# A change to a kernel

A Trainium2 kernel in Tile. Each change is traced through the code before it is run; then its result is given, and at the end why.

## The inputs

From the reference program:

~~~python
D_MODEL = 1024
BATCH = 1
SEQ = 256
DEPTH = 2
N_META = 16
BLOCK = 128
PAD = BLOCK - N_META
ROPE_THETA = 10000.0
NORM_EPS = 1e-6
MASK_VALUE = -1e30
MLA_HEADS = 8
MLA_Q_LORA = 256
MLA_KV_LORA = 128
MLA_NOPE = 64
MLA_ROPE = 32
MLA_V = 64
MLA_QK = MLA_NOPE + MLA_ROPE
SB_HEADS = 8
SB_HEAD_DIM = 64
DIFF_HEADS = 4
DIFF_HEAD_DIM = 64
DIFF_V_DIM = 2 * DIFF_HEAD_DIM
N_BRANCHES = 3
MLA_OUT = MLA_HEADS * MLA_V
SB_OUT = SB_HEADS * SB_HEAD_DIM
DIFF_QK = DIFF_HEADS * 2 * DIFF_HEAD_DIM
DIFF_OUT = DIFF_HEADS * DIFF_V_DIM
BRANCH_WIDTH = MLA_OUT + SB_OUT + DIFF_OUT
D_FF = 4 * D_MODEL
IN_SIZES = (MLA_Q_LORA, MLA_KV_LORA, MLA_ROPE,
            SB_OUT, SB_OUT, SB_OUT,
            DIFF_QK, DIFF_QK, DIFF_OUT,
            N_BRANCHES * D_MODEL)
IN_COLS = sum(IN_SIZES)
MOBA_HEAD_DIM = 128
MOBA_HEADS = D_MODEL // (2 * MOBA_HEAD_DIM)
MOBA_BLOCK = 256
MOBA_TOPK = 3
MOBA_QBLOCK = 32
GLA_DV = 128
GLA_HEADS = D_MODEL // (2 * GLA_DV)
GLA_DK = GLA_DV // 2
def setup_inputs(seed=0):
    out = dict(first_inputs(seed))
    for name, value in second_inputs(seed + 1).items():
        if name != "x":
            out[name + "_2"] = value
    return out
def setup_inputs(seed=0):
    import zlib
    import numpy as np
    out = dict(_drawn_inputs(seed))
    spreads = {}
    factors = {'mla_cq_norm_g': 8.0,
     'mla_ckv_norm_g': 6.136,
     'mla_q_norm_g': 8.0,
     'mla_k_norm_g': 7.693,
     'diff_q_norm_g': 3.447,
     'diff_k_norm_g': 3.57,
     'diff_out_norm_g': 3.11,
     'gate_b': 6.011,
     'rpe_bias_2': 10.772,
     'ev_gk_b_2': 8.0,
     'ev_norm_2': 27.923,
     'od_a_log_2': 3.989,
     'od_norm_2': 34.313}
    for name, (base, spread) in spreads.items():
        noise = np.random.default_rng([zlib.crc32(name.encode()), seed]).standard_normal(out[name].shape)
        drawn = base * np.exp(spread * noise) if base else spread * noise
        out[name] = __import__('jax').numpy.asarray(drawn.astype(out[name].dtype))
    for name, factor in factors.items():
        out[name] = (out[name] * factor).astype(out[name].dtype)
    return out
~~~

## The kernel

This version passes the check below. Parts that the changes do not touch are left out, as marked.

~~~python
import math
from contextlib import ExitStack
import numpy as np
import concourse.bass as bass
import concourse.tile as tile
from concourse import mybir
F32 = mybir.dt.float32
F32R = mybir.dt.float32r
BF16 = mybir.dt.bfloat16
I32 = mybir.dt.int32
AF = mybir.ActivationFunctionType
ALU = mybir.AluOpType
AX = mybir.AxisListType
PSUM = bass.MemoryType.PSUM
MUL, ADD, SUB, MAX = ALU.mult, ALU.add, ALU.subtract, ALU.max
LNEXP, EXPTANH, SILU = "natural_log_exp_and_others", "exp_and_others", "silu_and_others"
TABLED = (AF.Exp, AF.Ln, AF.Tanh, AF.Silu)
D = 1024
KD = 8
T = 272
S = 256
NM = 16
NEG = -1e30
EPS = 1e-6
# ... lines 25 to 34 left out
def constants():
# ... lines 36 to 66 left out
    mm = np.where(kk <= q, f(0), f(NEG))
# ... lines 68 to 70 left out
    ms = np.where(np.arange(16)[:, None] < np.arange(16)[None, :], f(0), f(NEG))
# ... lines 72 to 84 left out
    sq = np.zeros((128, 10, 8), f)
    for p in range(128):
# ... lines 87 to 89 left out
        for ch in range(2):
            sq[p, 4 + ch, 4 * ch + p // 32] = 1
    c["selq"] = sq.reshape(128, 80)
# ... lines 93 to 103 left out
def constants2():
# ... lines 105 to 107 left out
    c["ident"] = np.eye(128, dtype=f)
    c["ones"] = np.ones((128, 128), f)
# ... lines 110 to 152 left out
def masks2():
# ... lines 154 to 157 left out
    c["ident"] = np.eye(128, dtype=f)
    c["ones"] = np.ones((128, 128), f)
# ... lines 160 to 163 left out
def pack(d):
    off, o = {}, 0
    for n, a in d.items():
        off[n] = (o, a.shape[1])
        o += a.shape[1]
# ... lines 169 to 176 left out
def layout2(f, o):
    def t2(a):
        return np.concatenate([colvec(a[l]) for l in range(2)], 1)
    def rows(a, r0, n):
        m = np.zeros((128, a.shape[1]), np.float32)
# ... lines 182 to 216 left out
def prep(i):
# ... lines 218 to 221 left out
    o["xT"] = tok.T.reshape(8, 128, T).transpose(1, 0, 2)
# ... lines 223 to 242 left out
    sm = []
    for l in range(2):
        qg, kg = f["mla_q_norm_g"][l], f["mla_k_norm_g"][l]
        dq, dk = f["diff_q_norm_g"][l], f["diff_k_norm_g"][l]
        lam = np.zeros((128, 4), np.float32)
        lam[:64] = f["diff_lambda"][l].T
        sm += [colvec(f["ln1_g"][l]), colvec(f["mla_cq_norm_g"][l]), colvec(f["mla_ckv_norm_g"][l]),
               np.tile(qg[:64], 2)[:, None], np.tile(qg[64:], 4)[:, None],
               np.tile(kg[:64], 2)[:, None], np.tile(kg[64:], 4)[:, None],
               np.tile(dq, 2)[:, None], np.tile(dk, 2)[:, None],
               lam, f["diff_out_norm_g"][l][:, None], colvec(f["gate_b"][l]), colvec(f["ln2_g"][l])]
    o["small"] = np.concatenate(sm, 1)
# ... lines 255 to 258 left out
SM_NAMES = [("ln1", 8), ("cqg", 2), ("ckvg", 1), ("qng", 1), ("qrg", 1), ("kng", 1), ("krg", 1), ("dqg", 1),
            ("dkg", 1), ("lam", 4), ("dog", 1), ("gb", 24), ("ln2", 8)]
SM_W = sum(n for _, n in SM_NAMES)
class Prog:
    def __init__(self, tc, ap, dbg=None):
        self.tc, self.nc, self.ap, self.dbg = tc, tc.nc, ap, dbg or {}
        self.cur_set, self.in_set = None, []
    def mm(self, out, lhsT, rhs, start=True, stop=True, **k):
        self.nc.tensor.matmul(out, lhsT=lhsT, rhs=rhs, start=start, stop=stop, skip_group_check=True, **k)
    def act(self, out, src, func, **k):
        i = self.nc.scalar.activation(out, src, func, **k).ins
        if func in TABLED and not self.tc.in_control_flow:
            if self.cur_set:
                self.after(i, self.cur_set)
            self.in_set.append(i)
# ... lines 274 to 281 left out
    def split(self, hi, lo, src):
        self.act(hi, src, AF.Copy)
        self.nc.vector.tensor_tensor(lo, src, hi.bitcast(F32), op=SUB)
    def wload(self, src, n):
        nc = self.nc
        raw = self.p_wraw.tile([128, 1024], F32, name="wraw")
        nc.sync.dma_start(out=raw[:, :n], in_=src)
        hi = self.p_whl.tile([128, 1024], F32R, name="whi")
        lo = self.p_whl.tile([128, 1024], F32R, name="wlo")
        self.split(hi[:, :n], lo[:, :n], raw[:, :n])
        return hi, lo
    def lin(self, ps, w, xh, xl, nk, first=True, last=True):
        hi, lo = w
        for k in range(nk):
            c = slice(k * 128, (k + 1) * 128)
            self.mm(ps, hi[:, c], xh(k), first and k == 0, False)
            self.mm(ps, hi[:, c], xl(k), False, False)
            self.mm(ps, lo[:, c], xh(k), False, last and k == nk - 1)
    def rsq(self, out, ps, scale, newton=False, eps=EPS):
        nc = self.nc
        n = [ps.shape[0], ps.shape[1]]
        if not newton:
            self.act(out, ps, AF.Ln, scale=scale, bias=self.eps[:n[0]])
# ... lines 305 to 312 stand in the diff
        nc.vector.tensor_tensor(v, v, y, op=MUL)
        nc.vector.tensor_scalar(v, v, -0.5, 1.5, op0=MUL, op1=ADD)
        nc.vector.tensor_tensor(out, y, v, op=MUL)
    def dump(self, name, tile_ap):
        if name in self.dbg:
            self.nc.gpsimd.dma_start(out=self.ap[name], in_=tile_ap)
    def pool(self, ctx, name, bufs, **k):
        return ctx.enter_context(self.tc.tile_pool(name=name, bufs=bufs, **k))
    def load_consts(self, pool, name, table):
# ... lines 322 to 325 left out
    def load_masks(self, pool, tmp, name, table):
        off, w = pack(table)
        raw = tmp.tile([128, 1024], F32, name="wraw")[:, :w]
        self.nc.scalar.dma_start(out=raw, in_=self.ap[name])
        t = pool.tile([128, w], BF16, name=name)
        self.nc.vector.tensor_copy(t, raw)
        return {n: t[:, o:o + w] for n, (o, w) in off.items()}
    def setup(self, ctx):
        nc, ap = self.nc, self.ap
        self.p_res = self.pool(ctx, "res", 1)
        self.eps = self.p_res.tile([128, 1], F32, name="eps")
        nc.vector.memset(self.eps, EPS)
# ... lines 338 to 345 left out
    def pools1(self, ctx):
        nc, ap = self.nc, self.ap
        P = lambda *a, **k: self.pool(ctx, *a, **k)
# ... lines 349 to 351 left out
        self.p_tmp = P("tmp", 3)
        self.p_tmp3 = P("tmp3", 3)
        self.p_one = P("one", 1)
        self.p_L = P("L", 2)
        self.p_qk = P("qk", 2)
        self.p_v = P("v", 2)
        self.p_P = P("P", 1)
        self.p_g = P("g", 3)
        self.cb = self.p_c.tile([128, D], F32, name="cb")
        nc.scalar.dma_start(out=self.cb, in_=ap["c"].broadcast_to([128, D]))
# ... lines 362 to 365 left out
        self.ps_s = P("pss", 1, space=PSUM)
        self.ps_q = P("psq", 1, space=PSUM)
        self.ps_a = P("psa", 4, space=PSUM)
        nc.sync.dma_start(out=self.xT, in_=ap["xT"])
        sm = self.p_c.tile([128, 2 * SM_W], F32, name="sm")
        nc.scalar.dma_start(out=sm, in_=ap["small"])
        self.c = self.load_consts(self.p_c, "cst", CONST)
        self.sm = []
        off = 0
        for l in range(2):
            d = {}
            for n, w in SM_NAMES:
                d[n] = sm[:, off:off + w]
                off += w
            self.sm.append(d)
        self.identb = self.p_c.tile([128, 128], BF16, name="identb")
        nc.vector.tensor_copy(self.identb, self.c["ident"])
# ... lines 383 to 404 stand in the diff
        for t in range(2):
            ps = self.ps_s.tile([128, 512], F32, name="s")
            for c in range(4):
                nc.tensor.transpose(ps[:, c * 128:(c + 1) * 128], src[:, c, t * 128:(t + 1) * 128], self.c["ident"])
            nc.vector.tensor_copy(v[:, t], ps)
        z = self.meta_bd(src, heads, dv)
        vm = self.p_v.tile([128, 512], F32, name="vm")
        ps = self.ps_s.tile([128, 512], F32, name="s")
        n = heads // groups * NM
        for c in range(4):
            g = c * groups // 4
            nc.tensor.transpose(ps[:n, c * 128:(c + 1) * 128], z[:, c, g * n:(g + 1) * n], self.c["ident"])
        nc.vector.tensor_copy(vm[:n], ps[:n])
        return v, vm
    def meta_bd(self, src, heads, dv):
        nc = self.nc
        z = self.p_one.tile([128, 4, 128], F32, name="zbd")
        nc.gpsimd.memset(z, 0.0)
        per = 128 // dv
        for h in range(heads):
            c, r = h // per, (h % per) * dv
            nc.vector.tensor_copy(z[r:r + dv, c, h * NM:(h + 1) * NM], src[r:r + dv, c, S:T])
        return z
    def block1(self, l):
        nc, c, sm = self.nc, self.c, self.sm[l]
        ap = self.ap
# ... lines 431 to 437 stand in the diff
            ps = self.ps_mm.tile([128, 512], F32, name="mm")[:, :n]
            self.lin(ps, w, lambda k: hh[:, k, :n], lambda k: hl[:, k, :n], KD)
            return ps
        def small_norm(raw, ps_list, g, n, dim):
            ss = self.ps_s.tile([128, 512], F32, name="s")[:, :n]
            m = len(ps_list)
            for j, ps in enumerate(ps_list):
                nc.vector.tensor_copy(raw[:, j, :n], ps)
# ... lines 446 to 455 stand in the diff
        cql = self.p_P.tile([128, 2, T], F32R, name="cql", tag="P1")
# ... lines 457 to 475 stand in the diff
                self.mm(q.k, c["selk"][:rows, j * 8:(j + 1) * 8], sq[:rows], False, False)
            def query(q, ps, j):
                sq = tmp3.tile([128, T], F32, name="sq")[:, :N]
                self.act(sq, ps, AF.Square)
                w = c["selq"][:, (q.sel0 + j) * 8:(q.sel0 + j + 1) * 8]
                for ti, (t0, tn) in enumerate(tiles):
                    self.mm(q.q[:tn, ti * 8:ti * 8 + 8], sq[:, t0:t0 + tn], w, False, False)
# ... lines 483 to 499 stand in the diff
            ps = self.ps_s.tile([128, 512], F32, name="s")[:, :n]
            self.mm(ps, c["r%d" % d], src)
            t = tmp3.tile([128, T], F32, name="rt", tag="f")[:, :n]
            nc.vector.tensor_tensor(t, ps, c["sin%d" % d][:, :n], op=MUL)
            if not isinstance(dst, list):
                nc.vector.tensor_tensor(dst, src, c["cos%d" % d][:, :n], op=MUL)
                nc.vector.tensor_tensor(dst, dst, t, op=ADD)
                return
# ... lines 508 to 520 stand in the diff
        for j in range(8):
            ps = self.ps_mm.tile([128, 512], F32, name="mm")[:, :T]
            self.lin(ps, (wu[0][:, j * 128:], wu[1][:, j * 128:]), lambda k: ckh[:, 0], lambda k: ckl[:, 0], 1)
            if j < 4:
                sa.key(ps, j)
                self.act(kn[:, j], ps, AF.Copy, scale=sm["kng"])
            else:
                nc.vector.tensor_copy(vA[:, j - 4], ps)
        v_a = self.transpose_v(vA, 8, 64, 2)
        qa = one.tile([96, 8, T], F32, name="qa")
        wq = [self.wload(ap["w_uq"][l][:, 3 * j:3 * j + 3].rearrange("p m k c -> p (m k c)"), 768) for j in range(2)]
        for j in range(6):
            hi, lo = wq[j // 3]
            o = (j % 3) * 256
            ps = self.ps_mm.tile([128, 512], F32, name="mm")[:, :N]
            self.lin(ps, (hi[:, o:], lo[:, o:]), lambda k: cqh[:, k, :N], lambda k: cql[:, k, :N], 2)
            sa.query(ps, j)
            if j < 4:
                for i in range(2):
                    p = slice(64 * i, 64 * i + 64)
                    self.act(qa[:64, 2 * j + i, :N], ps[p], AF.Copy, scale=sm["qng"][p])
            else:
                t = tmp3.tile([128, T], F32, name="pre", tag="f")[:, :N]
                self.act(t, ps, AF.Copy, scale=sm["qrg"])
                rope([qa[64:96, 4 * (j - 4) + i, :N] for i in range(4)], t, 32, N)
        rqa = sa.queries(96)
        spread = sa.keys(96)
        ka = one.tile([96, 8, T], F32, name="ka")
        for j in range(4):
            ps = spread(2 * j, 2)
            for i in range(2):
                p = slice(64 * i, 64 * i + 64)
                nc.vector.tensor_tensor(ka[:64, 2 * j + i], kn[p, j], ps[p], op=MUL)
        for j in range(2):
            ps = spread(4 * j, 4)
            for i in range(4):
                p = slice(32 * i, 32 * i + 32)
                nc.vector.tensor_tensor(ka[64:96, 4 * j + i], krr[p], ps[p], op=MUL)
        outh = one.tile([128, 12, T], F32R, name="outh")
        outl = one.tile([128, 12, T], F32R, name="outl")
        def softmax(rq, g, score):
            P, sums = {}, {}
            for ti, (t0, tn) in enumerate(tiles):
                rs4 = rq[:tn, ti, 4 * g:4 * g + 4]
                mx = tmp.tile([128, 4], F32, name="mx")[:tn]
                sums[ti] = s4 = tmp.tile([128, 4], F32, name="sm%d" % ti)[:tn]
                if ti == 2:
                    ps = self.ps_a.tile([128, 512], F32, name="a")[:tn, :64]
                    for h in range(4):
                        score(ps[:, h * NM:(h + 1) * NM], 4 * g + h, t0, tn, S, NM, h == 0, False)
# ... lines 571 to 577 stand in the diff
                    nc.vector.tensor_reduce(s4, e, AX.X, ADD)
                else:
                    P[ti] = self.p_P.tile([128, 4, T], F32, name="P%d" % ti)
                    k0 = 0 if ti == 0 else 128
                    for h in range(4):
                        ps = self.ps_a.tile([128, 512], F32, name="a")[:, :T]
                        score(ps[:, k0:T], 4 * g + h, t0, tn, k0, T - k0, True, False)
                        self.mm(ps[:, t0:t0 + 128], self.identb, self.mb["mcaus"], False, True)
                        nc.vector.tensor_reduce(mx[:, h:h + 1], ps[:, k0:T], AX.X, MAX, negate=True)
                        nc.vector.tensor_tensor(mx[:, h:h + 1], mx[:, h:h + 1], rs4[:, h:h + 1], op=MUL)
                        self.act(P[ti][:, h, k0:T], ps[:, k0:T], AF.Exp, bias=mx[:, h:h + 1],
                                             scale=rs4[:, h:h + 1], accum_out=s4[:, h:h + 1])
                nc.vector.reciprocal(s4, s4)
            return P, sums
        def pv(P, v, g, hg, dv):
            vt, vm = v
            hm = hg * NM
            x1 = self.p_P.tile([128, 4, 128], F32, name="pt1")
            x0 = self.p_P.tile([128, 4, 256], F32, name="pt0")
            xm = self.p_P.tile([64, T], F32, name="ptm")
            ident = c["ident"]
            ps = self.ps_a.tile([128, 512], F32, name="a")
            for j in range(hg):
                nc.tensor.transpose(ps[:, j * 128:(j + 1) * 128], P[0][:, j, 0:128], ident)
            nc.vector.tensor_copy(x1[:, :hg].rearrange("p a b -> p (a b)"), ps[:, :hg * 128])
            for i in range(hg // 2):
                ps = self.ps_a.tile([128, 512], F32, name="a")
                for j in range(4):
                    nc.tensor.transpose(ps[:, j * 128:(j + 1) * 128], P[j % 2][:, i * 2 + j // 2, 128:256], ident)
                self.act(x0[:, i * 2:i * 2 + 2].rearrange("p a b -> p (a b)"), ps, AF.Copy)
            ps = self.ps_a.tile([128, 512], F32, name="a")[:, :T]
            for ti, (t0, tn) in enumerate(tiles):
                src = P[ti][:, 0:hg] if ti == 2 else P[ti][:, 0:hg, S:T]
                m = tmp.tile([128, 64], F32, name="pmeta")[:tn, :hm]
                nc.vector.tensor_copy(m.rearrange("p (h k) -> p h k", h=hg), src)
                nc.tensor.transpose(ps[:hm, t0:t0 + tn], m, ident[:tn, :tn])
            nc.vector.tensor_copy(xm[:hm, :N], ps[:hm, :N])
            for ch in range(2 * g, 2 * g + 2):
                o = self.ps_a.tile([128, 512], F32, name="a")[:, :N]
                for h in range(hg * g, hg * g + hg):
                    if h * dv // 128 != ch:
                        continue
                    r = h * dv % 128
                    cs = slice(h * dv, (h + 1) * dv)
                    self.mm(o[r:r + dv], vm[:hm, cs], xm[:hm, :N], True, False)
                    self.mm(o[r:r + dv, 0:256], vt[:, 1, cs], x0[:, h - hg * g], False, False)
                    self.mm(o[r:r + dv, 0:128], vt[:, 0, cs], x1[:, h - hg * g], False, True)
                yield ch, o
        def attn_mla():
            def score(ps, h, t0, tn, k0, kn_, start, stop):
                self.mm(ps, qa[:, h, t0:t0 + tn], ka[:, h, k0:k0 + kn_], start, stop)
            for g in range(2):
                P, r = softmax(rqa, g, score)
                for h in range(4):
                    for ti in range(2):
                        k0 = 0 if ti == 0 else 128
                        nc.vector.tensor_scalar(P[ti][:, h, k0:T], P[ti][:, h, k0:T], r[ti][:, h:h + 1], None, op0=MUL)
                if not last:
                    nc.vector.tensor_tensor(P[2], P[2], r[2][:, :, None].to_broadcast([16, 4, NM]), op=MUL)
                for ch, o in pv(P, v_a, g, 4, 64):
                    self.split(outh[:, ch, :N], outl[:, ch, :N], o)
        def attn_diff():
            def score(ps, m, t0, tn, k0, kn_, start, stop):
                self.mm(ps, dq[:, m // 2, t0:t0 + tn], self.kpad[:, m, k0:k0 + kn_], start, stop)
            for g in range(2):
                P, r = softmax(rqd, g, score)
                for ti in range(len(tiles)):
                    tn = tiles[ti][1]
                    rr = r[ti].rearrange("p (h j) -> p h j", j=2)
                    nc.vector.tensor_scalar(rr[:, :, 1], rr[:, :, 1], nlam[:tn], None, op0=MUL)
                    k0 = 128 if ti == 1 else 0
                    k1 = NM if ti == 2 else T
                    for h in range(2):
                        w = P[ti][:, h, k0:k1]
                        a = tmp3.tile([128, T], F32, name="dw", tag="f")[:tn, k0:k1]
                        nc.vector.tensor_scalar(a, P[ti][:, 2 * h + 1, k0:k1], r[ti][:, 2 * h + 1:2 * h + 2], None, op0=MUL)
                        nc.vector.scalar_tensor_tensor(w, P[ti][:, 2 * h, k0:k1], r[ti][:, 2 * h:2 * h + 1], a, op0=MUL, op1=ADD)
                for ch, o in pv(P, v_c, g, 2, 128):
                    s2 = tmp3.tile([128, T], F32, name="sq")[:, :N]
                    self.act(s2, o, AF.Square)
                    ss = self.ps_a.tile([128, 512], F32, name="a")[:, :N]
                    self.mm(ss, c["ones"], s2)
                    rs = tmp.tile([128, T], F32, name="rs1", tag="t")[:, :N]
                    self.rsq(rs, ss, 1.0 / 128)
                    of = tmp3.tile([128, T], F32, name="hf", tag="f")[:, :N]
                    nc.vector.scalar_tensor_tensor(of, o, dog, rs, op0=MUL, op1=MUL)
                    self.split(outh[:, 8 + ch, :N], outl[:, 8 + ch, :N], of)
        attn_mla()
# ... lines 666 to 683 stand in the diff
                dst = g if b else acc[:, m, :N]
# ... lines 685 to 699 stand in the diff
            t = tmp3.tile([128, T], F32, name="pre", tag="f")
            self.act(t, ps, AF.Copy, scale=sm["dkg"])
            rope(dk[:, j], t, 64, T)
        rqd = sd.queries(64)
        spread = sd.keys(64)
        for j in range(4):
            ps = spread(2 * j, 2)
            for i in range(2):
                p = slice(64 * i, 64 * i + 64)
# ... lines 709 to 715 stand in the diff
        for j in range(2):
            nc.vector.tensor_tensor(pr[:, j:j + 1], sm["lam"][:64, 2 * j:2 * j + 1], sm["lam"][:64, 2 * j + 1:2 * j + 2], op=MUL)
        ps = self.ps_s.tile([128, 512], F32, name="s")[:, :2]
        self.mm(ps, c["ones"][:64], pr)
        le = tmp.tile([128, 2], F32, name="le")
        self.act(le, ps, AF.Exp)
        nlam = tmp.tile([128, 1], F32, name="nlam")
        nc.vector.tensor_tensor(nlam, le[:, 1:2], le[:, 0:1], op=SUB)
        nc.vector.tensor_scalar(nlam, nlam, -lam_init, None, op0=ADD)
        dog = tmp.tile([128, 1], F32, name="dog")
        nc.vector.tensor_scalar(dog, sm["dog"], 1.0 - lam_init, None, op0=MUL)
# ... lines 727 to 743 stand in the diff
        for h in range(8):
            p = slice(64 * (h % 2), 64 * (h % 2) + 64)
            nc.vector.tensor_copy(kbd[p, h // 2, h * NM:(h + 1) * NM], sk[p, h, S:T])
        zm = self.ps_q.tile([128, 512], F32, name="k")[:, :N]
        for j in range(4):
            self.mm(zm, kbd[:, j], sq[:, j, :N], j == 0, j == 3 and last)
        if not last:
            self.mm(zm[:, S:T], self.identb, self.mb["mmetaT"], False, True)
        def softplus(dst, z):
            t = self.p_L.tile([128, 384], F32, name="spt")[:z.shape[0], :z.shape[1]]
            self.act(t, z, AF.Abs)
            self.act(t, t, AF.Exp, scale=-1.0)
            self.act(t, t, AF.Ln, bias=1.0)
# ... lines 757 to 760 left out
        aT = [self.p_P.tile([128, 2, 384], F32, name="aT%d" % g, tag=tg) for g, tg in enumerate(("P0", "P1", "pt0", "aT"))]
        for h in range(8):
            j = h // 2
            z = self.ps_a.tile([128, 512], F32, name="a")[:, :384]
            self.mm(z[:, 0:128], sk[:, h, 0:128], sq[:, j, 0:128], True, False)
            self.mm(z[:, 0:128], self.identb, self.mb["mstrT"], False, False)
            self.mm(z[:, 128:384], sk[:, h, 128:256], sq[:, j, 0:256], False, False)
# ... lines 768 to 772 left out
            self.act(aT[h // 2][:, h % 2], z, AF.Exp)
# ... lines 774 to 776 left out
        am = tmp.tile([128, T], F32, name="am", tag="t")[:, :N]
        self.act(am, zm, AF.Exp)
        vt, vm = v_b
        for ch in range(4):
            o = self.ps_a.tile([128, 512], F32, name="a")[:, :N]
            for h in (2 * ch, 2 * ch + 1):
                r = 64 * (h % 2)
                cs = slice(h * 64, (h + 1) * 64)
                self.mm(o[r:r + 64], vm[:, cs], am, True, False)
                self.mm(o[r:r + 64, 0:256], vt[:, 1, cs], aT[h // 2][:, h % 2, 128:384], False, False)
                self.mm(o[r:r + 64, 0:128], vt[:, 0, cs], aT[h // 2][:, h % 2, 0:128], False, True)
            self.split(outh[:, 4 + ch, :N], outl[:, 4 + ch, :N], o)
        merge(2)
        merge(1)
        mh = one.tile([128, KD, T], F32R, name="mh", tag="ka")
        ml = one.tile([128, KD, T], F32R, name="ml", tag="hl")
        for m in range(8):
            self.act(mh[:, m, :N], acc[:, m, :N], AF.Copy, scale=-1.0)
            nc.vector.scalar_tensor_tensor(ml[:, m, :N], acc[:, m, :N], -1.0, mh[:, m, :N].bitcast(F32), op0=MUL, op1=SUB)
        for m in range(8):
            w = self.wload(ap["w_out"][l, m].rearrange("p k c -> p (k c)"), 1024)
# ... lines 798 to 815 stand in the diff
            fh = one.tile([128, 12, T], F32R, name="fh", tag="outh")
            fl = one.tile([128, 12, T], F32R, name="fl", tag="outl")
            for m in range(fn):
                w = self.wload(ap["w_ff1"][l, f0 + m].rearrange("p k c -> p (k c)"), 1024)
                ps = self.ps_mm.tile([128, 512], F32, name="mm")[:, :N]
                self.lin(ps, w, lambda k: hh[:, k, :N], lambda k: hl[:, k, :N], KD)
                rl = tmp3.tile([128, T], F32, name="rl", tag="f")[:, :N]
                self.act(rl, ps, AF.Relu)
                r2 = tmp3.tile([128, T], F32, name="hf", tag="f")[:, :N]
                nc.vector.tensor_tensor(r2, rl, rl, op=MUL)
                self.split(fh[:, m, :N], fl[:, m, :N], r2)
                next(ada, None)
            for m in range(8):
                ps = self.ps_mm.tile([128, 512], F32, name="mm")[:, :N]
# ... lines 830 to 834 left out
                f = tmp3.tile([128, T], F32, name="f2", tag="f")[:, :N]
                nc.vector.tensor_tensor(f, ps, ms, op=MUL)
                nc.gpsimd.tensor_tensor(self.xT[:, m, :N], self.xT[:, m, :N], f, op=ADD)
                next(ada, None)
        self.dump("dbg_x%d" % l, self.xT[:, :, :S])
    def ada(self, l):
        nc, m = self.nc, self.modT[l]
        for n in range(0, 48, 2):
            w = self.p_one.tile([128, 2, D], F32, name="aw", tag=("qa", "ka")[n // 2 % 2])
# ... lines 844 to 851 left out
    def pools2(self, ctx, nw):
        P = lambda *a, **k: self.pool(ctx, *a, **k)
        self.p_wraw = P("wraw", nw)
        self.p_whl = P("whl", nw)
        self.p_tmp = P("tmp", 3)
        self.p_tmp3 = P("tmp3", 3)
        self.p_one = P("one", 1)
# ... lines 859 to 864 left out
    def layer_norm(self, t, g, b):
        nc, ones = self.nc, self.c2["ones"]
        ps = self.ps_s.tile([128, 512], F32, name="s")[:, :S]
        for k in range(KD):
            self.mm(ps, ones, t[:, k], k == 0, k == KD - 1)
        ss = self.ps_s.tile([128, 512], F32, name="s")[:, :S]
        for k in range(KD):
            nc.vector.scalar_tensor_tensor(t[:, k], ps, -1.0 / D, t[:, k], op0=MUL, op1=ADD)
            sq = self.p_tmp3.tile([128, T], F32, name="sq")[:, :S]
            self.act(sq, t[:, k], AF.Square)
            self.mm(ss, ones, sq, k == 0, k == KD - 1)
        rs = self.p_tmp.tile([128, T], F32, name="lnr", tag="t")[:, :S]
        self.rsq(rs, ss, 1.0 / D, newton=True, eps=1e-5)
        for k in range(KD):
            nc.vector.scalar_tensor_tensor(t[:, k], t[:, k], g[:, k:k + 1], rs, op0=MUL, op1=MUL)
            self.act(self.x[:, k], t[:, k], AF.Identity, bias=b[:, k:k + 1])
    def halves(self):
        a, b = slice(0, 128), slice(128, 256)
        return ((a, b), (b, a)) if self.rot else ((slice(0, S), slice(0, S)),)
    def mixer_in(self, l):
        nc = self.nc
        hh = self.p_one.tile([128, KD, S], F32R, name="hh", tag="hh")
        hl = self.p_one.tile([128, KD, S], F32R, name="hl", tag="hl")
        m = self.modT[l]
        for k in range(KD):
            h = self.p_tmp3.tile([128, T], F32, name="hf", tag="f")[:, :S]
            for dst, src in self.halves():
                nc.vector.tensor_scalar(h[:, dst], self.x[:, k, src], m[:, 8 + k:9 + k], m[:, k:k + 1], op0=MUL, op1=ADD)
            self.split(hh[:, k], hl[:, k], h)
        def proj(src):
            w = self.wload(src.rearrange("p k c -> p (k c)"), 1024)
            ps = self.ps_mm.tile([128, 512], F32, name="mm")[:, :S]
            self.lin(ps, w, lambda k: hh[:, k], lambda k: hl[:, k], KD)
            return ps
        return proj
    def mixer_out(self, l, w, oh, ol, tag="res"):
        nc = self.nc
        t = self.p_one.tile([128, KD, S], F32, name="res", tag=tag)
# ... lines 903 to 907 left out
            ps = self.ps_mm.tile([128, 512], F32, name="mm")[:, :S]
# ... lines 909 to 911 left out
    def gated_norm(self, o, w, gate, oh, ol):
        nc = self.nc
        sq = self.p_tmp3.tile([128, T], F32, name="sq")[:, :S]
        self.act(sq, o, AF.Square)
        ss = self.ps_s.tile([128, 512], F32, name="s")[:, :S]
        self.mm(ss, self.c2["ones"], sq)
        rs = self.p_tmp.tile([128, T], F32, name="gnr", tag="t")[:, :S]
        self.rsq(rs, ss, 1.0 / 128)
        of = self.p_tmp3.tile([128, T], F32, name="of", tag="f")[:, :S]
        nc.vector.scalar_tensor_tensor(of, o, w, rs, op0=MUL, op1=MUL)
        nc.vector.tensor_tensor(of, of, gate, op=MUL)
        self.split(oh, ol, of)
    def mixer_even(self, l):
        nc, ap, c, sm = self.nc, self.ap, self.c2, self.sm2
        with ExitStack() as ctx:
            self.pools2(ctx, 3)
            P = lambda *a, **k: self.pool(ctx, *a, **k)
            self.ps_mm = P("psmm", 2, space=PSUM)
            self.ps_s = P("pss", 2, space=PSUM)
            self.ps_a = P("psa", 4, space=PSUM)
            one, tmp, tmp3 = self.p_one, self.p_tmp, self.p_tmp3
            p_P = P("P", 2)
            ce = self.load_consts(one, "cste", CONSTE)
            A = lambda: self.ps_a.tile([128, 512], F32, name="a")
            ident = c["ident"]
            ps = A()[:4, :384]
            self.mm(ps, sm["rpe"][:32], ce["rpeoh"][:32])
            row = tmp.tile([4, 384], F32, name="brow")
            nc.vector.tensor_tensor(row, ps, ce["rpemask"][:4], op=ADD)
            scr = P("scr", 1, space=bass.MemoryType.DRAM).tile([4, 384], F32, name="scr")
            nc.scalar.dma_start(out=scr, in_=row)
# ... lines 943 to 947 left out
            proj = self.mixer_in(l)
# ... lines 949 to 951 left out
            for j in range(4):
                self.act(silu[:, j], proj(W[20 + j]), AF.Silu)
# ... lines 954 to 959 left out
            gk = one.tile([128, 2, S], F32, name="gk")
            nc.vector.tensor_copy(glr, proj(W[24])[:16])
            for j in range(2):
                nc.vector.tensor_copy(gq[:, j], proj(W[12 + j]))
            for j in range(2):
                nc.vector.tensor_copy(gk[:, j], proj(W[14 + j]))
            def values(base):
                vT = one.tile([128, 4, S], F32, name="vT")
                v = p_P.tile([128, 2, 512], F32, name="v")
                for j in range(4):
                    self.act(vT[:, j], proj(W[base + j]), AF.Copy)
                for t in range(2):
                    ps = A()
                    for j in range(4):
                        nc.tensor.transpose(ps[:, j * 128:(j + 1) * 128], vT[:, j, t * 128:(t + 1) * 128], ident)
                    nc.vector.tensor_copy(v[:, t], ps)
                return v
            g2 = tmp.tile([128, 2, S], F32, name="g2")
            ps = A()
            for j in range(2):
                self.mm(ps[:, j * S:(j + 1) * S], sm["gkw"][:16, j * 128:(j + 1) * 128], glr)
            u = one.tile([128, 2, S], F32, name="u")
            for j in range(2):
                self.act(u[:, j], ps[:, j * S:(j + 1) * S], AF.Identity, bias=sm["gkb"][:, j:j + 1])
            self.act(g2, u, AF.Abs)
            self.act(g2, g2, AF.Exp, scale=-1.0)
            self.act(g2, g2, AF.Ln, bias=1.0)
            nc.vector.scalar_tensor_tensor(u.rearrange("p a b -> p (a b)"), u.rearrange("p a b -> p (a b)"), 0.0,
                                           g2.rearrange("p a b -> p (a b)"), op0=ALU.min, op1=SUB)
            gN = one.tile([128, 2, S], F32, name="gN")
            ps = A()
            for t in range(2):
                for j in range(2):
                    nc.tensor.transpose(ps[:, t * S + j * 128:t * S + (j + 1) * 128], u[:, j, t * 128:(t + 1) * 128], ident)
# ... lines 994 to 1002 left out
            self.act(flat(eb), bT, AF.Exp)
            self.act(flat(enb), bT, AF.Exp, scale=-1.0)
            ke = one.tile([128, 4, S], F32, name="ke")
            nc.gpsimd.memset(ke, 0.0)
            for h in range(4):
                p = slice(64 * (h % 2), 64 * (h % 2) + 64)
                nc.vector.tensor_tensor(ke[p, h], gk[p, h // 2], enb[p, h // 2], op=MUL)
            self.act(flat(enb), sT, AF.Exp)
            nc.vector.tensor_tensor(flat(gk), flat(gk), flat(enb), op=MUL)
# ... lines 1012 to 1015 left out
            for t in range(2):
                for j in range(2):
                    nc.tensor.transpose(ps[:, t * S + j * 128:t * S + (j + 1) * 128], gk[:, j, t * 128:(t + 1) * 128], ident)
# ... lines 1019 to 1021 left out
            for t in range(2):
                ps = A()
                for h in range(4):
                    ts = slice(t * 128, (t + 1) * 128)
                    self.mm(ps[:, h * 128:(h + 1) * 128], ke[:, h, ts], qe[:, h // 2, ts])
                a = one.tile([128, 4, 128], F32, name="at%d" % t)
                nc.vector.tensor_tensor(a, ps.rearrange("p (h i) -> p h i", h=4),
                                        c["cum"][:, None, :].to_broadcast([128, 4, 128]), op=MUL)
# ... lines 1030 to 1087 left out
    def mixer_odd(self, l):
        nc, ap, c, sm, mb = self.nc, self.ap, self.c2, self.sm2, self.mb2
        with ExitStack() as ctx:
            self.pools2(ctx, 3)
            P = lambda *a, **k: self.pool(ctx, *a, **k)
# ... lines 1093 to 1095 left out
            one, tmp, tmp3 = self.p_one, self.p_tmp, self.p_tmp3
            co = self.load_consts(one, "csto", CONSTO)
            A = lambda: self.ps_a.tile([128, 512], F32, name="a")
            ident = c["ident"]
            W = ap["od_in"]
            proj = self.mixer_in(l)
# ... lines 1102 to 1108 left out
            ss = self.ps_s.tile([128, 512], F32, name="s")[:16, :S]
# ... lines 1110 to 1121 left out
            for n, dst in ((0, qT), (1, kT)):
                for h in range(8):
                    conv(8 * n + h, dst[:, h])
                    sq = tmp3.tile([128, T], F32, name="sq")[:, :S]
# ... lines 1126 to 1304 left out
                    po = self.ps_mm.tile([128, 512], F32, name="mm")[:, :256]
# ... lines 1306 to 1329 left out
    def moe(self, l):
        nc, ap, c, sm, mb = self.nc, self.ap, self.c2, self.sm2, self.mb2
        ident = c["ident"]
        with ExitStack() as ctx:
            P = lambda *a, **k: self.pool(ctx, *a, **k)
# ... lines 1335 to 1341 left out
            with ExitStack() as c1:
# ... lines 1343 to 1365 left out
                hh = p1.tile([128, KD, S], F32R, name="hh")
                hl = p1.tile([128, KD, S], F32R, name="hl")
# ... lines 1368 to 1375 left out
                        ps = self.ps_mm.tile([128, 512], F32, name="mm")[:, :S]
                        self.lin(ps, w, lambda k: hh[:, k], lambda k: hl[:, k], KD)
                        pp.append(ps)
                    s = self.p_tmp3.tile([128, T], F32, name="ss", tag="f")[:, :S]
# ... lines 1380 to 1385 left out
                        ps = self.ps_mm.tile([128, 512], F32, name="mm")[:, :S]
# ... lines 1387 to 1400 left out
    def route(self, l, lg, p, A):
        nc, c, sm, mb = self.nc, self.c2, self.sm2, self.mb2
        v = nc.vector
        ident = c["ident"]
# ... lines 1405 to 1408 left out
        self.act(f2(sc), lg, AF.Tanh, scale=0.5)
# ... lines 1410 to 1418 left out
        B = [128, 2, 8, 8]
# ... lines 1420 to 1446 left out
        ps = A()[:, :128]
# ... lines 1448 to 1451 left out
        v.scalar_tensor_tensor(f2(pp), ps, 1.0, f2(M), op0=ADD, op1=MUL)
        ps, pw = A()[:64, :S], A()[:64, :S]
# ... lines 1454 to 1461 left out
        ps = A()[:64, :2]
# ... lines 1463 to 1470 left out
        ps = A()[:64, :2]
# ... lines 1472 to 1480 left out
        ps = A()[:, :2 * NX]
# ... lines 1482 to 1485 left out
        ps = A()
# ... lines 1487 to 1491 left out
        ps = A()[:1, :32]
# ... lines 1493 to 1498 left out
    def experts(self, l, R, acc, hNh, hNl, p_w, Q):
        nc, ap, c = self.nc, self.ap, self.c2
        ident, identb = c["ident"], self.identb2
# ... lines 1502 to 1510 left out
        def gather(col, n):
            Dm = p_d.tile([128, 2, 4, 64], F32R, name="D")[:, :, :n]
            B = [128, 2, n, 64]
# ... lines 1514 to 1597 left out
    def run(self):
        nc, ap = self.nc, self.ap
        with ExitStack() as ctx:
            self.setup(ctx)
            self.xT = self.p_res.tile([128, KD, T], F32, name="xT")
# ... lines 1603 to 1643 left out
~~~

## The check

Each version is built for the chip and then run in the instruction-level simulator with its race detector on. The run must end, and the outputs must be finite and agree with the reference within bounds. A version can fail by a data race, a semaphore race, a deadlock, NaN or inf, wrong values, a read of memory that it has not written, or a refusal by the build. The simulator fills memory that was never written with NaN and refuses most reads of bytes that still belong to an earlier tile. Tile gives a tile its slot at its first write; tiles of one tag take their slots in the order in which the code first writes them, while other ready work may be reordered; a deadlock over slots is found when the kernel is built.

## Change 1, to the kernel above

~~~diff
--- before.py
+++ after.py
@@ -305,8 +305,14 @@
             self.act(out, out, AF.Exp, scale=-0.5)
             return
         v = self.p_tmp.tile([128, T], F32, name="rs_v", tag="t")[:n[0], :n[1]]
-        y = self.p_tmp.tile([128, T], F32, name="rs_y", tag="t")[:n[0], :n[1]]
-        nc.vector.tensor_scalar(v, ps, scale, eps, op0=MUL, op1=ADD)
+        if isinstance(eps, float):
+            nc.vector.tensor_scalar(v, ps, scale, eps, op0=MUL, op1=ADD)
+        else:
+            nc.vector.scalar_tensor_tensor(v, ps, scale, eps, op0=MUL, op1=ADD)
+        self.rsqrt(out, v)
+    def rsqrt(self, out, v):
+        nc = self.nc
+        y = self.p_tmp.tile([128, T], F32, name="rs_y", tag="t")[:v.shape[0], :v.shape[1]]
         self.act(y, v, AF.Ln)
         self.act(y, y, AF.Exp, scale=-0.5)
         nc.vector.tensor_tensor(v, v, y, op=MUL)
@@ -383,22 +389,22 @@
         self.mb = self.load_masks(self.p_c, self.p_wraw, "masks", MASKS)
         self.kpad = self.p_c.tile([128, 8, T], F32, name="kpad")
         nc.gpsimd.memset(self.kpad, 0.0)
-    def norm_in(self, g, N):
-        nc = self.nc
+    def scaled(self, g, N):
+        nc, one = self.nc, self.p_one
+        hh = one.tile([128, KD, T], F32R, name="hh")
+        hl = one.tile([128, KD, T], F32R, name="hl")
         ss = self.ps_s.tile([128, 512], F32, name="s")[:, :N]
+        for k in range(KD):
+            x, gk = self.xT[:, k, :N], g[:, k:k + 1]
+            self.act(hh[:, k, :N], x, AF.Copy, scale=gk)
+            nc.vector.scalar_tensor_tensor(hl[:, k, :N], x, gk, hh[:, k, :N].bitcast(F32), op0=MUL, op1=SUB)
         for k in range(KD):
             sq = self.p_tmp3.tile([128, T], F32, name="sq")[:, :N]
             self.act(sq, self.xT[:, k, :N], AF.Square)
             self.mm(ss, self.c["ones"], sq, k == 0, k == KD - 1)
-        rs = self.p_one.tile([128, T], F32, name="rs")[:, :N]
-        self.rsq(rs, ss, 1.0 / D, newton=True)
-        hh = self.p_one.tile([128, KD, T], F32R, name="hh")
-        hl = self.p_one.tile([128, KD, T], F32R, name="hl")
-        for k in range(KD):
-            h = self.p_tmp3.tile([128, T], F32, name="hf", tag="f")[:, :N]
-            nc.vector.scalar_tensor_tensor(h, self.xT[:, k, :N], g[:, k:k + 1], rs, op0=MUL, op1=MUL)
-            self.split(hh[:, k, :N], hl[:, k, :N], h)
-        return hh, hl
+        ms = one.tile([128, T], F32, name="ms")[:, :N]
+        nc.vector.tensor_scalar(ms, ss, 1.0 / D, EPS, op0=MUL, op1=ADD)
+        return hh, hl, ms
     def transpose_v(self, src, heads, dv, groups):
         nc = self.nc
         v = self.p_v.tile([128, 2, 512], F32, name="v")
@@ -431,7 +437,18 @@
         last = l == 1
         N = S if last else T
         one, tmp, tmp3 = self.p_one, self.p_tmp, self.p_tmp3
-        hh, hl = self.norm_in(sm["ln1"], T)
+        hh, hl, ms = self.scaled(sm["ln1"], T)
+        epv = one.tile([128, T], F32, name="epv")
+        nc.vector.tensor_scalar(epv, ms, EPS, None, op0=MUL)
+        rs = one.tile([128, T], F32, name="rs")
+        self.rsqrt(rs, ms)
+        ps = self.ps_s.tile([128, 512], F32, name="s")[:, :4]
+        nc.vector.memset(ps, 1.0)
+        for ti, t0 in enumerate((0, 128, 256)):
+            tn = min(128, T - t0)
+            self.mm(ps[:tn, ti:ti + 1], epv[:1, t0:t0 + tn], c["ones"][:1, :1])
+        ept = one.tile([128, 4], F32, name="ept")
+        nc.vector.tensor_copy(ept, ps)
         first = {"cq": 0, "ckv": 2, "kr": 3, "dq": 4, "dk": 8, "sbq": 12, "sbk": 16, "sbv": 20, "dv": 24, "g": 28}
         def proj(what, j, n):
             w = self.wload(ap["w_in"][l, first[what] + j].rearrange("p k c -> p (k c)"), 1024)
@@ -446,10 +463,10 @@
                 sq = tmp3.tile([128, T], F32, name="sq")[:, :n]
                 self.act(sq, ps, AF.Square)
                 self.mm(ss, c["ones"], sq, j == 0, j == m - 1)
-            rs = tmp.tile([128, T], F32, name="rs1", tag="t")[:, :n]
-            self.rsq(rs, ss, 1.0 / dim, newton=True)
+            r = tmp.tile([128, T], F32, name="rs1", tag="t")[:, :n]
+            self.rsq(r, ss, 1.0 / dim, newton=True, eps=epv[:, :n])
             for j in range(m):
-                nc.vector.scalar_tensor_tensor(raw[:, j, :n], raw[:, j, :n], g[:, j:j + 1], rs, op0=MUL, op1=MUL)
+                nc.vector.scalar_tensor_tensor(raw[:, j, :n], raw[:, j, :n], g[:, j:j + 1], r, op0=MUL, op1=MUL)
             return raw
         cq = self.p_P.tile([128, 2, T], F32, name="cq", tag="pt0")
         cqh = self.p_P.tile([128, 2, T], F32R, name="cqh", tag="P0")
@@ -457,19 +474,19 @@
         small_norm(cq, [proj("cq", 0, N), proj("cq", 1, N)], sm["cqg"], N, 256)
         self.split(cqh[:, :, :N], cql[:, :, :N], cq[:, :, :N])
         ckv = self.p_P.tile([128, 1, T], F32, name="ckv", tag="pt1")
-        ckh = self.p_P.tile([128, 1, T], F32R, name="ckh", tag="aT")
-        ckl = self.p_P.tile([128, 1, T], F32R, name="ckl", tag="ptm")
+        ck = self.p_P.tile([128, 2, T], F32R, name="ck", tag="aT")
+        ckh, ckl = ck[:, 0:1], ck[:, 1:2]
         small_norm(ckv, [proj("ckv", 0, T)], sm["ckvg"], T, 128)
         self.split(ckh, ckl, ckv)
         tiles = [(0, 128), (128, 128)] + ([] if last else [(256, 16)])
         class Sums:
-            def __init__(q, sel0):
-                q.ps = self.ps_q.tile([128, 512], F32, name="k")
-                q.k = q.ps[:8, :T]
-                q.q = q.ps[:, 400:424]
-                nc.vector.memset(q.k, 0.0)
-                nc.vector.memset(q.q, 0.0)
+            def __init__(q, bank, sel0, row, scaled):
+                q.row = slice(row, row + 8)
+                q.k = bank[q.row, :T]
+                q.q = bank[:, 400 + 24 * (row > 0):424 + 24 * (row > 0)]
                 q.sel0 = sel0
+                B = [128, 3, 8]
+                q.eps = (ept[:, :3, None].to_broadcast(B), epv[q.row]) if scaled else (EPS, EPS)
             def key(q, ps, j, rows=128):
                 sq = tmp3.tile([128, T], F32, name="sq")
                 self.act(sq[:rows], ps[:rows], AF.Square)
@@ -483,17 +500,23 @@
             def queries(q, dim):
                 o = one.tile([128, 3, 8], F32, name="rq%d" % q.sel0)
                 f = o.rearrange("p a b -> p (a b)")
-                self.rsq(f, q.q, 1.0 / dim, newton=True)
+                v = tmp.tile([128, 3, 8], F32, name="qv")
+                s3 = q.q.rearrange("p (a b) -> p a b", a=3)
+                if q.row.start:
+                    nc.vector.scalar_tensor_tensor(v, s3, 1.0 / dim, q.eps[0], op0=MUL, op1=ADD)
+                else:
+                    nc.vector.tensor_scalar(v, s3, 1.0 / dim, EPS, op0=MUL, op1=ADD)
+                self.rsqrt(f, v.rearrange("p a b -> p (a b)"))
                 nc.vector.tensor_scalar(f, f, dim ** -0.5, None, op0=MUL)
                 return o
             def keys(q, dim):
-                rk = tmp.tile([8, T], F32, name="rk", tag="t")
-                self.rsq(rk, q.k, 1.0 / dim, newton=True)
+                rk = tmp.tile([40, T], F32, name="rk", tag="t")[q.row]
+                self.rsq(rk, q.k, 1.0 / dim, newton=True, eps=q.eps[1])
                 def spread(h, n):
                     ps = self.ps_s.tile([128, 512], F32, name="s")[:, :T]
                     w = 128 // n
                     for i in range(n):
-                        self.mm(ps[w * i:w * i + w], c["ident"][:8, h + i:h + i + 1].to_broadcast([8, w]), rk)
+                        self.mm(ps[w * i:w * i + w], c["ident"][q.row, q.row.start + h + i:q.row.start + h + i + 1].to_broadcast([8, w]), rk)
                     return ps
                 return spread
         def rope(dst, src, d, n):
@@ -508,13 +531,24 @@
             nc.vector.tensor_tensor(src, src, c["cos%d" % d][:, :n], op=MUL)
             for i, o in enumerate(dst):
                 nc.vector.tensor_tensor(o, src[32 * i:32 * i + 32], t[32 * i:32 * i + 32], op=ADD)
-        krr = self.p_P.tile([128, T], F32, name="krr", tag="dk")
-        sa = Sums(0)
-        ps = proj("kr", 0, T)
-        sa.key(ps, 4, 32)
+        krr = self.p_P.tile([128, T], F32, name="krr", tag="ptm")
+        bank = self.ps_q.tile([128, 512], F32, name="k")
+        nc.vector.memset(bank[:40, :T], 0.0)
+        nc.vector.memset(bank[:, 400:448], 0.0)
+        sa = Sums(bank, 0, 0, False)
+        sd = Sums(bank, 6, 32, True)
         t = tmp3.tile([128, T], F32, name="pre", tag="f")
-        self.act(t, ps, AF.Copy, scale=sm["krg"])
+        nc.vector.tensor_tensor(t, proj("kr", 0, T), rs, op=MUL)
+        sa.key(t, 4, 32)
+        nc.vector.tensor_scalar(t, t, sm["krg"], None, op0=MUL)
         rope(krr, t, 32, T)
+        dq = self.p_qk.tile([128, 4, T], F32, name="dq", tag="q")
+        for j in range(4):
+            ps = proj("dq", j, N)
+            sd.query(ps, j)
+            t = tmp3.tile([128, T], F32, name="pre", tag="f")[:, :N]
+            nc.vector.tensor_scalar(t, ps, sm["dqg"], None, op0=MUL)
+            rope(dq[:, j, :N], t, 64, N)
         kn = self.p_P.tile([128, 4, T], F32, name="kn", tag="pt0")
         vA = one.tile([128, 4, T], F32, name="vT")
         wu = self.wload(ap["w_ukv"][l], 1024)
@@ -571,7 +605,7 @@
                     self.mm(ps, self.identb[:tn, :tn], self.mb["mmeta"][:tn], False, True)
                     p3 = ps.rearrange("p (h k) -> p h k", h=4)
                     nc.vector.tensor_reduce(mx, p3, AX.X, MAX)
-                    e = P[ti] = tmp.tile([16, 4, NM], F32, name="P2")
+                    e = P[ti] = self.p_P.tile([16, 4, NM], F32, name="P2")
                     nc.vector.tensor_tensor(e, p3, mx[:, :, None].to_broadcast([tn, 4, NM]), op=SUB)
                     nc.vector.tensor_tensor(e, e, rs4[:, :, None].to_broadcast([tn, 4, NM]), op=MUL)
                     self.act(e, e, AF.Exp)
@@ -666,18 +700,23 @@
         ngb = tmp.tile([128, 24], F32, name="ngb")
         nc.vector.tensor_scalar(ngb, sm["gb"], -1.0, None, op0=MUL)
         acc = one.tile([128, KD, T], F32, name="acc", tag="qa")
+        def gate(b, m):
+            g = self.p_g.tile([128, T], F32, name="g")[:, :N]
+            nc.vector.tensor_tensor(g, proj("g", 3 * m + b, N), rs[:, :N], op=MUL)
+            self.act(g, g, AF.Exp, bias=ngb[:, 8 * b + m:8 * b + m + 1], scale=-1.0)
+            nc.vector.tensor_scalar(g, g, 3e38, 1.0, op0=ALU.min, op1=ADD)
+            y = self.p_g.tile([128, T], F32, name="y")[:, :N]
+            self.act(y, g, AF.Ln)
+            self.act(y, y, AF.Exp, scale=-1.0)
+            nc.vector.tensor_tensor(g, g, y, op=MUL)
+            nc.vector.scalar_tensor_tensor(g, g, 2.0, y, op0=SUB, op1=MUL)
+            return g
         def merge(b):
+            g1 = gate(b, 0)
             for m in range(8):
                 if m % 2 == 0:
                     w = self.wload(ap["w_branch"][l, b, m // 2].rearrange("p m k c -> p (m k c)"), 1024)
-                g = self.p_g.tile([128, T], F32, name="g")[:, :N]
-                self.act(g, proj("g", 3 * m + b, N), AF.Exp, bias=ngb[:, 8 * b + m:8 * b + m + 1], scale=-1.0)
-                nc.vector.tensor_scalar(g, g, 3e38, 1.0, op0=ALU.min, op1=ADD)
-                y = self.p_g.tile([128, T], F32, name="y")[:, :N]
-                self.act(y, g, AF.Ln)
-                self.act(y, y, AF.Exp, scale=-1.0)
-                nc.vector.tensor_tensor(g, g, y, op=MUL)
-                nc.vector.scalar_tensor_tensor(g, g, 2.0, y, op0=SUB, op1=MUL)
+                g, g1 = g1, gate(b, m + 1) if m < 7 else None
                 o = 512 * (m % 2)
                 ps = self.ps_mm.tile([128, 512], F32, name="mm")[:, :N]
                 self.lin(ps, (w[0][:, o:], w[1][:, o:]), lambda k: outh[:, 4 * b + k, :N], lambda k: outl[:, 4 * b + k, :N], 4)
@@ -685,15 +724,7 @@
                 nc.vector.tensor_tensor(dst, g, ps, op=MUL)
                 if b:
                     nc.gpsimd.tensor_tensor(acc[:, m, :N], acc[:, m, :N], g, op=ADD)
-        dq = self.p_qk.tile([128, 4, T], F32, name="dq", tag="q")
         dk = self.p_P.tile([128, 4, T], F32, name="dk", tag="dk")
-        sd = Sums(6)
-        for j in range(4):
-            ps = proj("dq", j, N)
-            sd.query(ps, j)
-            t = tmp3.tile([128, T], F32, name="pre", tag="f")[:, :N]
-            nc.vector.tensor_scalar(t, ps, sm["dqg"], None, op0=MUL)
-            rope(dq[:, j, :N], t, 64, N)
         for j in range(4):
             ps = proj("dk", j, T)
             sd.key(ps, j)
@@ -709,7 +740,7 @@
                 nc.vector.tensor_tensor(self.kpad[p, 2 * j + i], dk[p, j], ps[p], op=MUL)
         vC = one.tile([128, 4, T], F32, name="vT")
         for j in range(4):
-            self.act(vC[:, j], proj("dv", j, T), AF.Copy)
+            nc.vector.tensor_tensor(vC[:, j], proj("dv", j, T), rs, op=MUL)
         v_c = self.transpose_v(vC, 4, 128, 2)
         lam_init = 0.8 - 0.6 * math.exp(-0.3 * l)
         pr = tmp.tile([64, 2], F32, name="lp")
@@ -727,17 +758,17 @@
         attn_diff()
         sq = self.p_qk.tile([128, 4, T], F32, name="sbq", tag="q")
         for j in range(4):
-            self.act(sq[:, j, :N], proj("sbq", j, N), AF.Copy, scale=0.125)
+            nc.vector.scalar_tensor_tensor(sq[:, j, :N], proj("sbq", j, N), 0.125, rs[:, :N], op0=MUL, op1=MUL)
         vB = one.tile([128, 4, T], F32, name="vT")
         for j in range(4):
-            self.act(vB[:, j], proj("sbv", j, T), AF.Copy)
+            nc.vector.tensor_tensor(vB[:, j], proj("sbv", j, T), rs, op=MUL)
         v_b = self.transpose_v(vB, 8, 64, 1)
         merge(0)
         for j in range(4):
             ps = proj("sbk", j, T)
             for i in range(2):
                 p = slice(64 * i, 64 * i + 64)
-                nc.vector.tensor_copy(self.kpad[p, 2 * j + i], ps[p])
+                nc.vector.tensor_tensor(self.kpad[p, 2 * j + i], ps[p], rs[p], op=MUL)
         sk = self.kpad
         kbd = self.p_one.tile([128, 4, 128], F32, name="zbd")
         nc.gpsimd.memset(kbd, 0.0)
@@ -798,18 +829,7 @@
             ps = self.ps_mm.tile([128, 512], F32, name="mm")[:, :N]
             self.lin(ps, w, lambda k: mh[:, k, :N], lambda k: ml[:, k, :N], KD)
             nc.vector.tensor_tensor(self.xT[:, m, :N], self.xT[:, m, :N], ps, op=ADD)
-        hh = one.tile([128, KD, T], F32R, name="hh")
-        hl = one.tile([128, KD, T], F32R, name="hl")
-        ss = self.ps_s.tile([128, 512], F32, name="s")[:, :N]
-        for k in range(KD):
-            x, g = self.xT[:, k, :N], sm["ln2"][:, k:k + 1]
-            self.act(hh[:, k, :N], x, AF.Copy, scale=g)
-            nc.vector.scalar_tensor_tensor(hl[:, k, :N], x, g, hh[:, k, :N].bitcast(F32), op0=MUL, op1=SUB)
-            sq = tmp3.tile([128, T], F32, name="sq")[:, :N]
-            self.act(sq, x, AF.Square)
-            self.mm(ss, c["ones"], sq, k == 0, k == KD - 1)
-        ms = one.tile([128, T], F32, name="rs")[:, :N]
-        nc.vector.tensor_scalar(ms, ss, 1.0 / D, EPS, op0=MUL, op1=ADD)
+        hh, hl, ms = self.scaled(sm["ln2"], N)
         nc.vector.reciprocal(ms, ms)
         ada = self.ada(l)
         for f0, fn in ((0, 12), (12, 12), (24, 8)):
~~~

### Trace

1. Hunks in order.
 - `rsq` splits: the affine step takes a float or tensor `eps`, and `rsqrt(out, v)` takes `y` from `tmp` tag "t".
 - `norm_in` becomes `scaled`: `hh`/`hl` hold x·g without the norm, and `ms` gets its own tag in `one`.
 - `block1` adds `epv`, a block-long `rs`, an "s" bank of 4 columns, and `ept`.
 - `small_norm` passes `eps=epv[:, :n]`.
 - `ckh`/`ckl` become halves of `ck` (tag "aT").
 - `Sums` shares one "k" bank: rows 0:8 and 32:40, columns 400:424 and 424:448.
 - `queries`, `keys` and `spread` follow that row.
 - `krr` moves to tag "ptm", and the `dq` loop moves ahead of MLA.
 - `P2` moves to `p_P`.
 - `gate` runs one step ahead in `merge`.
 - The v, sbq and sbk evacuations multiply by `rs`.
 - The ln2 block calls `scaled`.

2. `rsqrt` destroys its argument through `tensor_tensor(v, v, y)`. Is `ms` needed afterwards? In `block1`, `epv = ms*EPS` is traced before `self.rsqrt(rs, ms)`, and `ms` is not read after it. The ln2 call reads a fresh `ms`. The Newton step remains out = y(1.5 − 0.5·v·y²).

3. Algebra of eps. A raw projection r equals the true one divided by rs, with rs² = 1/ms. So true·rsqrt(mean(true²)+EPS) = r·rsqrt(mean(r²)+EPS·ms), and `epv` is exactly EPS·ms. `cq`, `ckv`, `dq` and `dk` are raw and use it. MLA queries come from normalised `cq`, and nope keys from normalised `ckv`, so plain EPS is right. `kr` enters `sa.key` after `op=MUL` with `rs`, so it is also in true scale.

4. Remaining raw projections. `dv`, `sbv`, `sbk` and `g` multiply by `rs`, and `sbq` uses 0.125·rs. With that, all ten entries of `first` are handled. The gate computes exp(−(proj·rs) − gb), as before.

5. `ept`. The trips are t0 = 0, 128, 256 with tn = 128, 128, 16. Each matmul has K=1, M=tn, N=1 and start=True, into columns 0, 1, 2. A later start clears bits in the bank but not data, and none of the three accumulates. Rows 16:128 of column 2 and all of column 3 keep the memset value 1.0, so the copy of `ps[:, :4]` reads only written bytes. `epv` row 0 stands for every row, since the sum came through `ones`.

6. Shared bank. `memset(bank[:40, :T])` and `memset(bank[:, 400:448])` come first, and every later matmul into it uses start=False. Could rows 0:8 and 32:40 disturb each other? They are in different quadrants. Column ranges 0:272, 400:424 and 424:448 are disjoint and end at 448 of 512. On a zeroed region, accumulating and overwriting agree; the Trainium skill's PSUM page states this idiom for trn2. Column 2 of the query sums is still zero in layer 1, where the third tile is absent; its v is EPS or `ept`, both positive.

7. Does another "k" tile want the slot while `bank` lives? The next printed one is `zm`, after `attn_diff`. The last reads of `bank`, in `sd.queries` and `sd.keys`, are before that. No circular wait arises with one buffer.

8. `sd.keys` operands. `rk` is rows 32:40 of a [40, T] tile. `v` is `[:8]` at partition 0. The `scalar_tensor_tensor` reads `bank[32:40]` (PSUM) and `epv[32:40]` (SBUF) and writes `v` at 0: one PSUM input, one SBUF tensor input. The last `tensor_tensor(out, y, v)` has both inputs at 0 and its output at 32, over 8 partitions. `spread` takes `ident[32:40, 32+h+i]` against `rk[32:40]`, both starting at 32, so it selects row h+i. Rows 0:32 of that tile are never read. With n=2 the outputs start at 0 and 64.

9. Row tiles in one bank: both `spread` matmuls use row start 32 and write different quadrants. The single "s" buffer separates them from K=128 users through its readers. In the "k" bank every matmul starts at row 0, so the K=32 key and K=128 writes overlap in rows rather than occupying separate row tiles. The output at partition 32 with M=8 is a 32-aligned column tile.

10. `queries`: `v` is [128,3,8] and `s3` is a 3-D view of 24 PSUM columns. The sd branch adds `ept[:, :3, None]` broadcast, an SBUF read with step 0. `rsqrt` gets the [128,24] view. Shapes agree.

11. Tag "t", 3 buffers: `keys` needs v, y, rk, first written in that order, which is three. `small_norm` needs v, y, r, also three. The "t" tile in `queries` is only y.

12. Moved tags. `ck` takes 2·272·4 = 2176 bytes in "aT", whose tile is 3072; its last read is the `wu` loop, before `aT`. `krr` lives in "ptm" from rope to the `ka` loop; `xm` is first written in `pv`, later. `kn` follows `cq` in "pt0" as before. `P2` with one buffer: group 1 waits for the `pv` copy of group 0, which is earlier code. `dq` then `sbq` rotate in two "q" slots.

13. Does the gate prefetch deepen weight slots? Previously, after branch weight w: gate 0, gate 1, last use. Now: gate 1, gate 2, last use. That is again two loads. At m=7 no gate is issued, and m=2 loads w before gate 3. `g` keeps at most two live of three, and each gate's PSUM tile is consumed inside `gate`. The depth of `p_whl` is left out.

14. Names: `rs` in `attn_diff` is local to it, and `small_norm` uses `r`. `rs` and `epv` have own tags with one writer per layer. In ln2, `hl` waits for `ml` (same tag), whose readers are the earlier w_out matmuls. `scaled` keeps one "s" tile, read into `ms` before the next.

15. Table order: `scaled` uses only Copy and Square, outside `TABLED`. `rsqrt` in `block1` stands where the old norm had its Ln and Exp.

16. Space: plus `ms` 1088, `epv` 1088, `ept` 16, `P2` 256, `qv` 3·96; minus 3·256. That is about 2 KiB net. The total cannot be formed because pool lines are left out.

17. Weighing: no step found a fault. The riskiest new access is the sd key path at partitions 32:40, closed by `c["ident"][q.row, q.row.start + h + i...]` matching `rk`'s start and by the `bank[:40, :T]` memset. Residual risk is the unseen SBUF total and the builder's view of the 32-row placement. The forecast is that the version should pass.

Verdict before the run: it passes the check (chance of passing: 82 in 100).

### Result

The version passed the check.

## Why change 1 passed

A near version produced NaN or inf:

~~~text
NonfiniteError: dt.float32@qv_1253_set:[[24, 128], [1, 24]]_acted has 896 nonfinite elements, 29.166666666666668%
~~~

From that version to this one:

~~~diff
--- before.py
+++ after.py
@@ -444,5 +444,5 @@
         self.rsqrt(rs, ms)
         ps = self.ps_s.tile([128, 512], F32, name="s")[:, :4]
-        nc.vector.memset(ps, 0.0)
+        nc.vector.memset(ps, 1.0)
         for ti, t0 in enumerate((0, 128, 256)):
             tn = min(128, T - t0)
~~~

The easiest place to break was the unused part of the shared query sums. `for ti, t0 in enumerate((0, 128, 256))` writes only 16 rows of `ept` column 2, and `q.query` writes at most 16 rows of the third tile's eight sums, which otherwise keep the zero from `nc.vector.memset(bank[:, 400:448], 0.0)`. `queries` still normalises all 128 partitions and 24 columns.

On those 112 rows the `sd` branch computes 0/64 + `ept`, so the fill of `ps` becomes the argument of the logarithm. With `nc.vector.memset(ps, 1.0)` it is 1, and `rsqrt` stays finite.

The near version differs only in `memset(ps, 0.0)`. Its `qv` is then 0, and `self.act(y, v, AF.Ln)` gives minus infinity. The message counts 896 nonfinite elements: (128 − 16) × 8 = 896, and 896 of 128 × 24 = 3072 is 29.17%. The count and the tile name pin the cause; that the `Ln` is the instruction meant is likely.

The `sa` branch adds the constant `EPS`, so it needs no such fill. `softmax` reads only `rq[:tn, ti, ...]`, so these rows reach no result. The deciding rule, no logarithm of zero on any processed lane, comes from the code and the message.

On a chip. No chip run of this version is shown, and a pass in the simulator leaves that open.

The trace in hindsight. The forecast was right. Steps 5 and 6 together decided it: step 5 finds that rows 16:128 keep 1.0, and step 6 that v is "EPS or `ept`, both positive".

The reasoning is only partly there. Step 5 justifies the fill by "reads only written bytes", which a fill of 0.0 would also satisfy. Step 6 speaks of zero sums only for layer 1, though rows 16:128 are zero in layer 0 too. Step 17 ranks the key path as riskiest instead.

Step 13 left the depth of `p_whl` open, and step 16 the SBUF total; its net recounts to 1968 bytes. The pass settles both as far as the build goes, and also the builder's acceptance of the placement at partition 32.

To carry over. When a per-row epsilon tile replaces a constant in a reciprocal square root, check that its padding rows are positive as well as written, wherever the sums beside them are zero and the whole tile is processed.
